# A change to a kernel

A Trainium2 kernel in Tile. Each change is traced through the code before it is run; then its result is given, and at the end why.

## The inputs

From the reference program:

~~~python
D_MODEL = 1024
BATCH = 1
SEQ = 512
DEPTH = 1
BRANCH_WIDTH = D_MODEL
N_BRANCH = 3
EPS = 1e-6
NEG_INF = -1e30
FORCED = 1e4
LRU_WIDTH = BRANCH_WIDTH
LRU_BLOCKS = 8
LRU_BLOCK = LRU_WIDTH // LRU_BLOCKS
CONV_WIDTH = 4
LRU_C = 8.0
NSA_HEADS = 16
NSA_KV_HEADS = 4
NSA_GROUP = NSA_HEADS // NSA_KV_HEADS
NSA_HEAD_DIM = BRANCH_WIDTH // NSA_HEADS
NSA_WIDTH = NSA_HEADS * NSA_HEAD_DIM
CMP_BLOCK = 32
CMP_STRIDE = 16
CMP_HIDDEN = 256
SLC_BLOCK = 64
SLC_TOP_N = 8
SLC_Q_BLOCK = 64
WINDOW = 256
Q_BLOCK = 128
GLA_HEADS = 4
GLA_KEY_WIDTH = D_MODEL // 2
GLA_VALUE_WIDTH = BRANCH_WIDTH
GLA_DK = GLA_KEY_WIDTH // GLA_HEADS
GLA_DV = GLA_VALUE_WIDTH // GLA_HEADS
GLA_GATE_RANK = 16
GLA_TAU = 16.0
GLA_CHUNK = 32
REL_BUCKETS = 32
REL_MAX_EXACT = 16
REL_MAX_DIST = 128
D_FF = -(-8 * D_MODEL // (3 * 256)) * 256
IN_WIDTH = sum(IN_SIZES)
DEPTH_2 = 2
N_MIXERS = 2
SSD_D_INNER = 2 * D_MODEL
SSD_HEAD_DIM = 64
SSD_N_HEADS = SSD_D_INNER // SSD_HEAD_DIM
SSD_N_GROUPS = 4
def setup_inputs(seed=0):
    out = dict(first_inputs(seed))
    for name, value in second_inputs(seed + 1).items():
        if name != "x":
            out[name + "_2"] = value
    return out
def setup_inputs(seed=0):
    import zlib
    import numpy as np
    out = dict(_drawn_inputs(seed))
    spreads = {}
    factors = {'lru_b_gates': 8.0,
     'ssd_conv_b_2': 8.0,
     'ssd_d_2': 8.0,
     'ssd_norm_w_2': 8.0,
     'moe_b_router_group_2': 8.0,
     'moe_b_router_expert_2': 7.078}
    for name, (base, spread) in spreads.items():
        noise = np.random.default_rng([zlib.crc32(name.encode()), seed]).standard_normal(out[name].shape)
        drawn = base * np.exp(spread * noise) if base else spread * noise
        out[name] = jnp.asarray(drawn.astype(out[name].dtype))
    for name, factor in factors.items():
        out[name] = (out[name] * factor).astype(out[name].dtype)
    return out
~~~

## The kernel

This version passes the check below. Parts that the changes do not touch are left out, as marked.

~~~python
import math
from contextlib import ExitStack
import numpy as np
import concourse.bass as bass
import concourse.tile as tile
from concourse import mybir
F = mybir.dt.float32
R = mybir.dt.float32r
BF = mybir.dt.bfloat16
I32 = mybir.dt.int32
AF = mybir.ActivationFunctionType
OP = mybir.AluOpType
# ... lines 13 to 16 left out
D = 1024
# ... lines 18 to 22 left out
class Fill:
    def __init__(self):
        self.q = []
# ... lines 26 to 37 left out
    for _ in range(n):
        next(gen)
        yield
class Scratch:
    def __init__(self, t):
        self.t, self.at = t, 0
    def tile(self, shape, dtype, **kw):
        n = int(np.prod(shape[1:]))
        v = self.t[:shape[0], self.at:self.at + n]
        self.at += n
        return v if len(shape) == 2 else v.rearrange("p (a b) -> p a b", b=shape[-1])
class Cols:
    def __init__(self):
        self.parts, self.at, self.n = [], {}, 0
# ... lines 52 to 55 left out
        self.at[name] = (self.n, a.shape[1])
# ... lines 57 to 60 left out
def make_consts():
# ... lines 62 to 75 left out
    fr = np.float32(500000.0) ** (-np.arange(0, 16, 2, dtype=np.float32) / np.float32(16))
# ... lines 77 to 94 left out
    for i in range(16):
        for t in range(128):
            if cd[i, t] >= 0:
# ... lines 98 to 105 stand in the diff
        self.cst = ctx.enter_context(tc.tile_pool(name="cst", bufs=1))
        self.ps = self.pool(ctx, "ps", space=PSUM)
        cols, c32 = make_consts()
        self.c_at = cols.at
        self.c = self.cst.tile([128, cols.n], F, name="c128")
        nc.sync.dma_start(self.c, a["c128"])
        self.ident = self.cc("ident")
        self.fine = False
        self.half = self.cst.tile([128, 16], F, name="mhalf")
# ... lines 115 to 125 stand in the diff
        return self.c[:, o:o + n]
    def pool(self, st, name, bufs=1, **kw):
        kw.setdefault("reuse_waits", "tile")
        return st.enter_context(self.tc.tile_pool(name=name, bufs=bufs, **kw))
# ... lines 130 to 139 left out
    def row(self, pool, ap, n, name):
        t = pool.tile([128, n], F, name=name)
        self.nc.sync.dma_start(t, bass.AP(tensor=ap.tensor, offset=ap.offset, ap=[[0, 128], [1, n]]))
        return t
    def split(self, raw, hi, lo):
# ... lines 145 to 156 stand in the diff
            nc.sync.dma_start(t[:, :kn, o:o + n],
                              w[r0:r0 + 128 * kn, c0:c0 + n].rearrange("(k p) f -> p k f", p=128))
            o += n
        self.split(t[:, :kn, :o], hi[:, :kn, :o], lo[:, :kn, :o])
        return hi, lo
    def g_fm(self, segs, x, evac, K=8):
        nc = self.nc
        width = sum(n for _, _, n in segs)
        nt = -(-width // 128)
        ps = [None] * nt
        for kc in range(0, K, 4):
            kn = min(4, K - kc)
            hi, lo = self.piece(segs, kc * 128, kn)
            for j in range(nt):
# ... lines 171 to 173 left out
                for k in range(kn):
                    xh, xl = x(kc + k)
                    for i, (w, v) in enumerate(((hi, xh), (hi, xl), (lo, xh))):
# ... lines 177 to 181 left out
    def g_tm(self, segs, x, evac, K=8, wrow=0, tok=lambda v, t: v[:, 128 * t:128 * t + 128]):
# ... lines 183 to 185 left out
        for kc in range(0, K, 4):
            kn = min(4, K - kc)
            hi, lo = self.piece(segs, wrow + kc * 128, kn)
            for t in range(4):
                if kc == 0:
                    ps[t] = self.mm()
                for k in range(kn):
                    xh, xl = x(kc + k)
                    for i, (w, v) in enumerate(((hi, xh), (lo, xh), (hi, xl))):
# ... lines 195 to 199 left out
    def g_out(self, w, x, evac, wrow=0):
        nc = self.nc
        ws = [self.piece([(w, 512 * h, 512)], wrow, 4) for h in range(2)]
        for t in range(4):
            for h in range(2):
                ps = self.mm()
                for k in range(4):
                    xh, xl = x(k)
                    for i, (v, wv) in enumerate(((xh, ws[h][0]), (xh, ws[h][1]), (xl, ws[h][0]))):
                        nc.tensor.matmul(ps, lhsT=v[:, 128 * t:128 * t + 128], rhs=wv[:, k],
                                         start=(k == 0 and i == 0), stop=(k == 3 and i == 2))
# ... lines 211 to 227 stand in the diff
        hi, lo = self.piece2(segs, 0)
        for j in range(-(-width // 128)):
            m = min(128, width - 128 * j)
            ps = self.mm("lin", "lin")
            for k in range(8):
                xh, xl = x(k)
                for i, (w, v) in enumerate(((hi, xh), (hi, xl), (lo, xh))):
# ... lines 235 to 240 left out
    def g_tm2(self, segs, x, evac, tok=lambda v, t: v[:, 128 * t:128 * t + 128]):
        nc = self.nc
        width = sum(n for _, _, n in segs)
        hi, lo = self.piece2(segs, 0)
        for t in range(4):
            ps = self.mm("lin", "lin")
            for k in range(8):
                xh, xl = x(k)
                for i, (w, v) in enumerate(((hi, xh), (lo, xh), (hi, xl))):
# ... lines 250 to 256 left out
        for _ in self.g_fm(*a, **kw):
            pass
    def lin_tm(self, *a, **kw):
        for _ in self.g_tm(*a, **kw):
# ... lines 261 to 264 left out
        self.nc.vector.tensor_scalar(v, ss, scale, eps, op0=OP.mult, op1=OP.add)
# ... lines 266 to 268 left out
    def softplus(self, pool, out, y, n, name):
        nc = self.nc
        t = lambda s: pool.tile([128, n], F, name=name + s)
        ab, z, d, s, s2, p, m = (t(x) for x in ("a", "z", "d", "s", "q", "p", "m"))
        nc.scalar.activation(ab, y, AF.Abs)
        nc.scalar.activation(z, ab, AF.Exp, scale=-1.0)
# ... lines 275 to 306 left out
class Block1:
# ... lines 308 to 320 left out
    def block1_in(self, st, hT):
        nc, a = self.nc, self.a
        with ExitStack() as s2:
            p = self.pool(s2, "in0", bufs=2)
            x = p.tile([128, 4, D], F, name="x0", bufs=1)
            g = p.tile([128, D], F, name="g0", bufs=1)
# ... lines 327 to 331 left out
            for t in range(4):
                j = p.tile([128, D], F, name="j0")
                ss = p.tile([128, 1], F, name="ss0", bufs=4)
                nc.scalar.activation(j, x[:, t], AF.Square, accum_out=ss)
                r = self.rsqrt(p, ss, 1.0 / D, 1e-6, "r0")
                nc.vector.scalar_tensor_tensor(x[:, t], x[:, t], r, g, op0=OP.mult, op1=OP.mult)
                self.transpose_split(x[:, t], hT[0], hT[1], t)
# ... lines 339 to 345 stand in the diff
        sp = p.tile([128, 8], F, name="lamsp")
        self.softplus(p, sp, y, 8, "lamt")
# ... lines 348 to 350 left out
        nc.vector.tensor_scalar(self.m2sp, sp, -2.0, None, op0=OP.mult)
        nc.vector.tensor_scalar(self.m4sp, sp, -4.0, None, op0=OP.mult)
        nc.vector.tensor_scalar(self.hbg, self.v_bg, 0.5, None, op0=OP.mult)
    def lru(self, hT, yd):
        nc, a = self.nc, self.a
        p, q = self.lp, self.lp2
# ... lines 357 to 362 stand in the diff
            nc.gpsimd.memset(xp[:, :3], 0.0)
            nc.scalar.activation(xp[:, 3:], ps, AF.Copy)
            cw = lambda w: self.v_cw[:, w * 8 + n:w * 8 + n + 1]
            xc = q.tile([128, 512], F, name="xc")
            nc.scalar.activation(xc, ps, AF.Identity, bias=self.v_cb[:, n:n + 1], scale=cw(3))
            for w in (2, 1, 0):
                nc.vector.scalar_tensor_tensor(xc, xp[:, w:w + 512], cw(w), xc, op0=OP.mult, op1=OP.add)
            def gates():
                th = []
# ... lines 372 to 378 stand in the diff
                nc.scalar.activation(t, th[0], AF.Tanh, bias=self.m2sp[:, n:n + 1], scale=self.m2sp[:, n:n + 1])
                e = q.tile([128, 512], F, name="e")
                nc.scalar.activation(e, th[0], AF.Exp, bias=self.m4sp[:, n:n + 1], scale=self.m4sp[:, n:n + 1])
                r0 = q.tile([128, 512], F, name="r0", tag="r0")
                nc.vector.tensor_scalar(r0, e, 0.5, 0.5, op0=OP.mult, op1=OP.add)
                nc.vector.scalar_tensor_tensor(e, t, 1.0, r0, op0=OP.subtract, op1=OP.mult)
                nc.vector.scalar_tensor_tensor(w4[:, j], e, 2.0, r0, op0=OP.add, op1=OP.mult)
                nc.vector.scalar_tensor_tensor(a4[:, j], t, 1.0, w4[:, j], op0=OP.add, op1=OP.mult)
                nc.vector.scalar_tensor_tensor(u4[:, j], th[1], 1.0, xc, op0=OP.add, op1=OP.mult)
                nc.gpsimd.tensor_tensor(u4[:, j], u4[:, j], w4[:, j], op=OP.mult)
            later.append(gates)
# ... lines 390 to 397 left out
        def tail(hf, T):
            t4, w4, a4, u4, g4 = T
            nc.scalar.activation(t4, t4, AF.Sqrt, scale=-0.25)
            for j in range(4):
                u = u4[:, j]
                nc.gpsimd.tensor_tensor(u, u, t4[:, j], op=OP.mult)
                h = q.tile([128, 512], F, name="h", tag="r0")
# ... lines 405 to 428 left out
    def nsa_tables(self, st, q):
        nc, a = self.nc, self.a
        p = self.np0 = self.pool(st, "nsa0", side="right")
        self.kcH = p.tile([128, 4, 32], R, name="kcH")
        self.kcL = p.tile([128, 4, 32], R, name="kcL")
        self.vc = p.tile([32, 4, 128], R, name="vc")
# ... lines 435 to 442 left out
        nc.sync.dma_start(t31, bass.AP(tensor=r31.tensor, offset=r31.offset, ap=[[0, 32], [1, 16]]))
        nc.vector.tensor_tensor(tb, tb, t31, op=OP.subtract)
# ... lines 445 to 454 left out
        nc.gpsimd.memset(self.cb[:, :, 0:15], 0.0)
# ... lines 456 to 463 stand in the diff
        self.nsa_bias(0, lambda h: self.ring[h][:, 256:512])
    def cmp_setup(self, st):
# ... lines 466 to 486 left out
            yield from self.g_fm2([(self.a["w_in"][0], 3072 + 256 * ty, 256)], x, ev)
# ... lines 488 to 494 stand in the diff
            ph = self.mm("ph", "lg")
            for j in range(16):
                nc.tensor.matmul(ph[:, 0:155], lhsT=w1[j // 8][:, j % 8, 128 * m:128 * m + 128],
# ... lines 498 to 542 left out
    def nsa_q(self, g, x):
        Q = self.nQ[g] = self.ngp.tile([128, 4, 512], R, name="Q", bufs=2)
        nc = self.nc
        H, L = (slice(0, 64), slice(64, 128))[::1 - 2 * (g % 2)]
        def ev(j, ps):
            for h in range(2):
                s = ps[64 * h:64 * h + 64]
                hi = Q[H, 2 * j + h]
# ... lines 551 to 588 left out
    def nsa_bias(self, g, dst):
# ... lines 590 to 593 left out
    def nsa_cmp(self, g):
        nc, sp = self.nc, self.nsp
        Q = self.nQ[g]
        H = slice(64 * (g % 2), 64 * (g % 2) + 64)
        pc = self.mm("pc", "lg")
# ... lines 599 to 621 left out
    def nsa_a(self, g, b, ty, out):
        nc, sp = self.nc, self.nsp
        Q, (KH, KL) = self.nQ[g], self.nK[g]
        H = slice(64 * (g % 2), 64 * (g % 2) + 64)
# ... lines 626 to 636 left out
        for h in range(4):
            at = h % per * n
# ... lines 639 to 662 left out
    def nsa_pv(self, O, src, V, first, last, n=128):
        nc, tp = self.nc, self.ntp
        pt = self.tp()
        for h in range(4):
            nc.tensor.transpose(pt[:n, 128 * h:128 * h + 128], src(h), self.ident)
        ph = tp.tile([128, 512], R, name="ph")[:n]
        pl = tp.tile([128, 512], R, name="pl")[:n]
# ... lines 670 to 672 left out
    def nsa_c(self, g, b, ty, A, C, yd):
        nc, sp = self.nc, self.nsp
        S = A
        V = self.nV[g]
        if ty == 0:
            self.nO = self.acc("O")
            order = [(kb, kb) for kb in range(b + 1)]
        elif b == 0:
            order = [(0, 0)]
        else:
            order = [(0, b - 1), (1, b)] + ([(2, b - 2)] if b >= 2 else [])
        O = self.nO
        for i, (pos, kb) in enumerate(order):
            self.nsa_pv(O, lambda h: S[h][:, 128 * pos:128 * pos + 128], V[:, kb, ty], ty == 0 and i == 0, False)
            yield
        if ty == 0:
            return
# ... lines 690 to 696 stand in the diff
                          y.rearrange("p (h q) -> p h q", h=4))
        yield
    def nsa(self, x, yd, fills):
        steps = [(g, b, ty) for g in range(4) for b in range(4) for ty in range(2)]
# ... lines 701 to 707 stand in the diff
        for n, (g, b, ty) in enumerate(steps):
            if n % 8 == 0:
# ... lines 710 to 714 left out
            if n < 31:
                if n % 8 == 1 and g < 3:
                    self.nsa_bias(g + 1, lambda h: bias[:, h])
                if n % 8 == 7:
                    fill.flush()
                    for h in range(4):
                        (nc.scalar.copy if h % 2 else nc.gpsimd.tensor_copy)(self.ring[h][:, 256:512], bias[:, h])
                after = self.nsa_a(*steps[n + 1], nxt)
            hp = lambda: self.tc.high_priority(offset=0)
# ... lines 724 to 766 left out
    def gla_head(self, h, yd):
        nc, p, q = self.nc, self.gp2, self.gp3
        qk, v, og = self.gT[h]
        ss = p.tile([128, 4], F, name="gss")
# ... lines 771 to 774 left out
        nc.scalar.activation(la, pg, AF.Abs, bias=self.v_ba[:, h:h + 1])
        nc.scalar.activation(la, la, AF.Exp, scale=-1.0)
        nc.scalar.activation(la, la, AF.Ln, bias=1.0)
# ... lines 778 to 803 left out
        at = self.mm("at", "lg")
# ... lines 805 to 834 left out
        st = None
# ... lines 836 to 866 left out
    def gla(self, x, yd, proj, extra):
        fill = Fill()
        for h in range(4):
# ... lines 870 to 874 left out
            for _ in self.gla_head(h, yd):
# ... lines 876 to 879 left out
    def merge_gates(self, hT, b, p, th, lin, cols):
        nc = self.nc
        for c in range(1024 // cols):
            def ev(j, ps):
                t = p.tile([128, 512], F, name="mth", bufs=8)
                th.append(t)
# ... lines 886 to 888 left out
    def merge_branch(self, b, yd, acc, p, th, mh):
        nc, a = self.nc, self.a
# ... lines 891 to 897 stand in the diff
            def ev(j, ps):
                o = acc[:, 4 * c + j]
                t = th[4 * c + j]
# ... lines 901 to 905 left out
                if b == 2:
                    hi, lo = mh[0][:, 4 * c + j], mh[1][:, 4 * c + j]
                    nc.scalar.activation(hi, o, AF.Copy, scale=0.5)
                    nc.vector.scalar_tensor_tensor(lo, o, 0.5, hi, op0=OP.mult, op1=OP.subtract)
            self.lin_fm([(a["w_branch"][0, b], 512 * c, 512)], lambda k: (yh[:, k], yl[:, k]), ev)
    def norm_add(self, p, o, ss, g, x, name, t):
        nc = self.nc
# ... lines 913 to 920 stand in the diff
            p = self.pool(s2, "out1", bufs=2)
            o = p.tile([128, 4, D], F, name="o1", bufs=1)
            ss = p.tile([128, 8], F, name="o1ss", bufs=1)
            s2_ = p.tile([128, 4], F, name="h2ss", bufs=1)
            g1 = self.row(p, a["norm_g"][0, 1], D, "g1")
            g2 = self.row(p, a["norm_g"][0, 2], D, "g2")
            xs = a["x"][0].rearrange("(t p) f -> p t f", p=128)
            for t in range(4):
                nc.sync.dma_start(x1[:, t], xs[:, t])
            for h in range(2):
                def ev(t, ps):
                    sl = slice(512 * h, 512 * h + 512)
                    nc.scalar.activation(o[:, t, sl], ps, AF.Copy)
# ... lines 934 to 940 stand in the diff
                        nc.vector.scalar_tensor_tensor(o[:, t], x1[:, t], r, g2, op0=OP.mult, op1=OP.mult)
# ... lines 942 to 944 left out
    def ffn(self, hT, x1):
        nc, a = self.nc, self.a
        w1, w2 = a["w_ffn_in"][0], a["w_ffn_out"][0]
# ... lines 948 to 954 stand in the diff
                H = {}
                for c in range(c0, c1):
                    sg = [None] * 2
                    def ev(j, ps):
# ... lines 959 to 962 left out
                        else:
                            t = sg[j - 2]
                            nc.vector.tensor_tensor(t, t, ps, op=OP.mult)
                            hi = p.tile([128, 512], R, name="hh", bufs=14)
                            lo = p.tile([128, 512], R, name="hl", bufs=14)
                            nc.scalar.activation(hi, t, AF.Copy, scale=0.5)
                            nc.vector.scalar_tensor_tensor(lo, t, 0.5, hi, op0=OP.mult, op1=OP.subtract)
                            H[2 * (c - c0) + j - 2] = (hi, lo)
# ... lines 971 to 977 stand in the diff
                        nc.vector.tensor_tensor(w, ps, w, op=OP.add)
# ... lines 979 to 985 stand in the diff
        tc = self.tc
        yd = [tc.dram_tile([8, 128, 512], F, name=f"yd{i}") for i in range(3)]
        with ExitStack() as s1:
            hp = self.pool(s1, "hT")
            hT = [hp.tile([128, 8, 512], R, name=f"hT{i}") for i in range(2)]
            x = lambda k: (hT[0][:, k], hT[1][:, k])
            self.b1_setup(s1)
            th = []
            with ExitStack() as sb, ExitStack() as sr, ExitStack() as sc:
# ... lines 995 to 1008 left out
                with ExitStack() as s2:
# ... lines 1010 to 1012 left out
                    gh = self.pool(s2, "glah", bufs=1)
# ... lines 1014 to 1027 stand in the diff
                        for _ in self.cmp_hidden(1):
                            fill.step(1)
# ... lines 1030 to 1034 left out
                        self.ntp = self.pool(s3, "nsat", bufs=2)
                        self.nsp = self.pool(s3, "nsas", side="right")
# ... lines 1037 to 1048 left out
                    rest = self.gla(x, yd[2], lambda h: self.gla_project(h, x, gh[h % 2]),
                                    self.merge_gates(hT, 0, tp, th, self.g_fm2, 256))
                    rest.flush()
                sb.close()
                self.banks(s1, mm=4)
                with ExitStack() as s2:
                    mp = self.pool(s2, "mrg1")
                    mh = [mp.tile([128, 8, 512], R, name=f"mh{i}") for i in range(2)]
                    with ExitStack() as s3:
                        p = self.pool(s3, "mrg2", bufs=1)
                        acc = p.tile([128, 8, 512], F, name="macc")
                        for b in range(3):
                            if b:
                                th = []
# ... lines 1063 to 1067 left out
                    x1 = self.xres.tile([128, 4, D], F, name="x1")
# ... lines 1069 to 1072 left out
class Block2:
    ALPHA = 4.0 ** 0.25
    def layer_norm(self, p, x, t, sums, g, b, y, j):
# ... lines 1076 to 1079 left out
        ss = p.tile([128, 1], F, name="lnss", bufs=4)
# ... lines 1081 to 1086 left out
    def ssd(self, x):
        nc, a, tc = self.nc, self.a, self.tc
        w = a["ssd_w_in_2"][0]
        with ExitStack() as st:
# ... lines 1091 to 1113 left out
            def ev_dt(j, ps):
# ... lines 1115 to 1128 left out
                pc = self.tp()
# ... lines 1130 to 1174 left out
            def prep(g, c):
# ... lines 1176 to 1179 left out
                src = csd[8 * g:8 * g + 8, cl]
# ... lines 1181 to 1202 left out
            def main(g, c, pre, state, y):
                xsT, BT, CT, Bt = B[g]
                csB, xs, xr, t = pre
                hs = slice(8 * g, 8 * g + 8)
                cl = slice(128 * c, 128 * c + 128)
# ... lines 1208 to 1223 left out
                for e in range(8):
                    nc.tensor.matmul(yd[:, 64 * e:64 * e + 64], lhsT=csB[:, e], rhs=xr[:, 64 * e:64 * e + 64],
# ... lines 1226 to 1233 stand in the diff
                def ev_z(t, ps):
                    z = q.tile([128, 512], F, name="zt", tag="zt", bufs=1)
# ... lines 1236 to 1238 left out
                    ss = q.tile([128, 1], F, name="yss", bufs=4)
                    nc.scalar.activation(z, y[:, t], AF.Square, accum_out=ss)
                    r = self.rsqrt(q, ss, 1.0 / 512.0, 1e-5, "yr")
                    nc.vector.scalar_tensor_tensor(y[:, t], y[:, t], r, nwr, op0=OP.mult, op1=OP.mult)
                yield from self.g_tm([(w, 512 * g, 512)], xx, ev_z)
            def finish(g, y):
                for t in range(4):
                    c = slice(128 * t, 128 * t + 128)
# ... lines 1247 to 1250 left out
                    nc.scalar.activation(yh[:, :, c], v, AF.Copy)
                    nc.vector.tensor_tensor(yl[:, :, c], v, yh[:, :, c], op=OP.subtract)
# ... lines 1253 to 1290 left out
            rows = q.tile([128, 2, D], F, name="lnrows", tag="xsT")
# ... lines 1292 to 1298 left out
class Attn:
# ... lines 1300 to 1325 left out
    def att(self, x):
        nc, a = self.nc, self.a
        w = a["attn_w_qkv_2"][0]
        with ExitStack() as st:
            self.banks(st, lin=2, lg=2)
            xp = self.pool(st, "xT3")
            xT = [xp.tile([128, 8, 512], R, name=f"xT{i}") for i in range(2)]
# ... lines 1333 to 1337 left out
            p = self.pool(st, "att3")
            cos, sin = self.rope_tables(p, p2)
# ... lines 1340 to 1346 stand in the diff
                self.aT[g] = {}
            fill = Fill()
            fill.add(self.att_qk(0, w, xx, cos, sin), self.att_v(0, w, xx))
            fill.flush()
            for g, nxt in ((0, [self.att_qk(2, w, xx, cos, sin), self.att_v(2, w, xx)]),
# ... lines 1352 to 1355 left out
                for k, (i, h) in enumerate(steps):
# ... lines 1357 to 1368 left out
            for k, (i, h) in enumerate(steps):
                if k == 4:
                    S1 = big("S1", "kT")
                Ss.append(self.att_a(1, i, h, ML[1], None if k < 4 else S1[:, k - 4]))
# ... lines 1373 to 1404 left out
            rows = big("lnrows", "qT", (128, 2, D))
# ... lines 1406 to 1446 left out
        for half in range(2):
# ... lines 1448 to 1451 left out
    def att_a(self, g, i, par, ML, S=None):
# ... lines 1453 to 1456 left out
        k0 = 128 * (i - nk + 1)
# ... lines 1458 to 1532 left out
class Moe:
# ... lines 1534 to 1550 left out
        for n, _ in enumerate(units):
# ... lines 1552 to 1572 left out
    def moe_topk(self, p, ts):
# ... lines 1574 to 1594 left out
        m, ix = [], s4("ix")
# ... lines 1596 to 1606 left out
        g0, g1 = self.gate[0][:, ts], self.gate[1][:, ts]
# ... lines 1608 to 1613 left out
        tt(g1, g0, ex, op=OP.mult)
# ... lines 1615 to 1647 left out
    def moe_spill(self, keep, p):
        nc = self.nc
        tt, ts, stt = nc.vector.tensor_tensor, nc.vector.tensor_scalar, nc.vector.scalar_tensor_tensor
        buf, at = p.tile([128, 1024], F, name="spill", tag="OH"), [0]
# ... lines 1652 to 1660 left out
        st = T(32)
        tt(st, end, nb, op=OP.subtract)
# ... lines 1663 to 1669 left out
        ts(key, key, far, None, op0=OP.subtract)
# ... lines 1671 to 1678 left out
        nc.vector.tensor_reduce(et, cmp, axis=AX.X, op=OP.add)
        ts(et, et, 31.0, None, op0=OP.min)
        self.etab = keep.tile([128, 17], I32, name="etab")
        nc.vector.tensor_copy(self.etab[:, 0:16], et)
        nc.vector.tensor_copy(self.etab[:, 16:17], end[:, 31:32])
    def mload(self, src, t):
# ... lines 1685 to 1720 stand in the diff
        for w in (wg, wu):
            wv = w.rearrange("o (p k) f -> p (o k) f", k=8)
# ... lines 1723 to 1725 left out
    def expert_up(self, piece, XG):
        nc, q = self.nc, self.mq
        sb = []
        for which in range(2):
            ps = self.mm()
            n = 0
            for h in range(2):
                pc = piece()
                for hl in range(2):
                    for k in range(4):
                        nc.tensor.matmul(ps, lhsT=XG(4 * h + k), rhs=pc[hl][:, k], start=(n == 0), stop=(n == 15))
# ... lines 1737 to 1742 left out
            sb.append(s)
        return sb
    def expert_mid(self, sb):
        nc, q = self.nc, self.mq
        pt = self.tp()
        for n, s in enumerate(sb):
# ... lines 1749 to 1751 left out
        th = q.tile([128, 256], F, name="mth")
        nc.scalar.activation(th, pt[:, 0:256], AF.Tanh, scale=0.5)
        nc.vector.scalar_tensor_tensor(th, th, 1.0, pt[:, 0:256], op0=OP.add, op1=OP.mult)
        nc.vector.scalar_tensor_tensor(th, th, 0.5, pt[:, 256:512], op0=OP.mult, op1=OP.mult)
        H = q.tile([128, 4, 2, 64], R, name="H", bufs=2)
        tv = th.rearrange("p (j s) -> p j s", j=4)
        nc.scalar.activation(H[:, :, 0], tv, AF.Copy)
        nc.vector.tensor_tensor(H[:, :, 1], tv, H[:, :, 0], op=OP.subtract)
        return H
    def expert_down(self, piece, H, Y, half, gate):
        nc, q = self.nc, self.mq
        py = [self.mm("py0"), self.mm("py1")]
        for h in range(2):
            pc = piece()
            for k in range(2):
# ... lines 1767 to 1773 stand in the diff
            nc.scalar.activation(ys, py[n][64:128], AF.Copy, scale=gate)
            nc.vector.scalar_tensor_tensor(Y[64 * half:64 * half + 64, 512 * n:512 * n + 512], py[n][0:64], gate, ys,
                                           op0=OP.mult, op1=OP.add)
    def slots_out(self, rows, Y, tok):
        nc, q = self.nc, self.mq
        yy = self.myy.tile([128, 2, D], R, name="yy")
        sel = q.tile([128, 512], R, name="sel", bufs=3)
        nc.vector.tensor_scalar(sel[rows], self.iota[rows], tok[rows], None, op0=OP.is_equal)
        nc.scalar.activation(yy[rows, 0], Y[rows], AF.Copy)
        nc.vector.tensor_tensor(yy[rows, 1], Y[rows], yy[rows, 0], op=OP.subtract)
        return rows, yy, sel
    def combine(self, x, group, alpha=1.0, done=None):
        nc = self.nc
        for t in range(4):
            for h in range(2):
                s = slice(512 * h, 512 * h + 512)
                ps = self.acc("cmb")
                if done is not None:
                    nc.tensor.matmul(ps, lhsT=self.ident, rhs=x[:, t, s], start=True, stop=False)
                n = 0
                for rows, yy, sel in group:
                    for hl in range(2):
                        nc.tensor.matmul(ps, lhsT=sel[rows, 128 * t:128 * t + 128], rhs=yy[rows, hl, s],
                                         start=(n == 0 and done is None), stop=(n == 2 * len(group) - 1))
# ... lines 1798 to 1807 left out
    def moe_overflow(self, i, x, X2, wg, wu, wd):
        nc, tc, q = self.nc, self.tc, self.mq
        n = nc.values_load(self.etab[0:1, 16:17], min_val=0, max_val=15)
        with tc.For_i(0, n) as j:
            e = nc.sync.value_load(self.etab[0:1, bass.ds(j, 1)], min_val=0, max_val=31)
            W = [q.tile([128, 4, 4, 128], R, name="XG", bufs=2) for _ in range(2)]
            eq = [W[0][:, :, 0, 0:64], W[0][:, :, 0, 64:128]]
            OH = W[0][:, :, 1, 0:64]
            for k in range(2):
                nc.vector.tensor_tensor(eq[k], self.cc("sio")[:, None, :].to_broadcast([128, 4, 64]),
                                        self.rk[k][:, :, None].to_broadcast([128, 4, 64]), op=OP.is_equal)
                nc.vector.tensor_scalar(self.rk[k], self.rk[k], 64.0, None, op0=OP.subtract)
            nc.vector.tensor_tensor(OH, eq[0], eq[1], op=OP.add)
            XG = W[1].rearrange("p e k f -> p (e k) f")[:, 0:8]
            for k in range(8):
                ps = self.acc("xg")
                for hl in range(2):
                    for t in range(4):
                        nc.tensor.matmul(ps[:, 64 * hl:64 * hl + 64], lhsT=X2[t][:, hl, k::8], rhs=OH[:, t],
# ... lines 1827 to 1834 left out
            tg = q.tile([128, 2], F, name="otg")
            self.token_gate(tg[0:64, 0:1], tg[0:64, 1:2], ps[0:64, 0:1], ps[0:64, 1:2], ps[0:64, 2:3])
# ... lines 1837 to 1846 stand in the diff
    def token_gate(self, tok, gate, v, gh, gl):
        nc = self.nc
# ... lines 1849 to 1851 left out
    def gather(self, e, X2):
        nc, q = self.nc, self.mq
        OH = q.tile([128, 4, 256], R, name="OH")
# ... lines 1855 to 1859 left out
        for kk in range(2):
            xg = q.tile([128, 4, 4, 128], R, name="XG", bufs=2)
            XG.append(xg)
            for k in range(4):
                ps = self.acc("xg")
                for hl in range(2):
                    for t in range(4):
                        nc.tensor.matmul(ps[:, 256 * hl:256 * hl + 256], lhsT=X2[t][:, hl, 4 * kk + k::8], rhs=OH[:, t],
# ... lines 1868 to 1874 left out
        for pr in range(2):
# ... lines 1876 to 1880 left out
            for u in range(2):
                r = slice(64 * u, 64 * u + 64)
# ... lines 1883 to 1886 left out
        return XG
    def moe(self, x, i, done=None):
# ... lines 1889 to 1896 stand in the diff
            self.msrc, self.mready, self.mcount = [], [], 0
            v = [self.mviews(wg[e:e + 1], wu[e:e + 1], wd[e:e + 1]) for e in range(32)]
            for e in range(33):
                self.msrc += (v[e][:4] if e < 32 else []) + (v[e - 1][4:] if e else [])
# ... lines 1901 to 1913 left out
            with ExitStack() as s1, ExitStack() as sx:
                xp = self.pool(sx, "mx")
                X2 = [xp.tile([128, 2, D], R, name=f"X{t}") for t in range(4)]
# ... lines 1917 to 1919 left out
                nc.gpsimd.tensor_tensor(self.lt16[:, 0], self.cc("le"), self.ident, op=OP.subtract)
                nc.gpsimd.memset(self.lt16[:, 1], 1.0)
                for t in range(4):
                    nc.scalar.activation(X2[t][:, 0], x[:, t], AF.Copy)
                    (nc.gpsimd, nc.vector)[t % 2].tensor_tensor(X2[t][:, 1], x[:, t], X2[t][:, 0], op=OP.subtract)
                self.moe_slots(r, p)
                self.moe_values(r, p)
                self.mzero = p.tile([128, 1], F, name="mzero")
# ... lines 1928 to 1931 left out
                for e in range(33):
# ... lines 1933 to 1943 left out
                    if e < 32:
                        H = self.expert_mid(sb)
# ... lines 1946 to 1955 left out
                    group.append(self.slots_out(slice(0, 128), Y, self.tok[:, c:c + 1]))
# ... lines 1957 to 1960 left out
                rows = self.myy.tile([128, 2, D], F, name="lnrows", tag="yy")
                for n, v in enumerate((a["ln_g_2"][i, 1], a["ln_b_2"][i, 1])):
                    self.bc_row(rows[:, n], v)
                def norm(t):
                    self.layer_norm(q, x, t, self.msum[:, t], rows[:, 0], rows[:, 1],
                                    q.tile([128, D], F, name="lny", tag="OH"), q.tile([128, D], BF, name="lnj", tag="ys"))
                    if done is not None:
# ... lines 1968 to 1973 stand in the diff
        x = self.x
# ... lines 1975 to 1985 left out
def kernel(**inputs):
# ... lines 1987 to 1991 left out
    for name in _INS + ["c128", "c32"]:
        v = cols.array() if name == "c128" else c32 if name == "c32" else np.ascontiguousarray(inputs[name])
        arrays[f"in_{name}_dram"] = v
        aps[name] = nc.dram_tensor(f"in_{name}_dram", v.shape, mybir.dt.from_np(v.dtype), kind="ExternalInput").ap()
    out = nc.dram_tensor("out_0_dram", (1, S, D), F, kind="ExternalOutput").ap()
# ... lines 1997 to 2000 left out
~~~

## The check

Each version is built for the chip and then run in the instruction-level simulator with its race detector on. The run must end, and the outputs must be finite and agree with the reference within bounds. A version can fail by a data race, a semaphore race, a deadlock, NaN or inf, wrong values, a read of memory that it has not written, or a refusal by the build. The simulator fills memory that was never written with NaN and refuses most reads of bytes that still belong to an earlier tile. Tile gives a tile its slot at its first write; tiles of one tag take their slots in the order in which the code first writes them, while other ready work may be reordered; a deadlock over slots is found when the kernel is built.

## Change 1, to the kernel above

~~~diff
--- before.py
+++ after.py
@@ -98,8 +98,30 @@
                 ohc[b[i, t], i, t] = 1.0
     c32 = np.concatenate([oh, np.broadcast_to(neg, (32, 384)), ohc.reshape(32, -1)], 1)
     return c, np.ascontiguousarray(c32, np.float32)
+class Slot:
+    def __init__(self, base, i):
+        pair = lambda name, n, at: [base.in_slot(f"{k}{name}_{i}", i, [128, n], d, 4 * at) for k, d in (("raw", F), ("lo", R))]
+        self.whole = pair("", 2048, 0)
+        self.cut = {c: (pair(f"a{c}", c, 0), pair(f"b{c}", 2048 - c, c)) for c in (1024, 1536)}
+    def rest(self, nc, hi, n, cut):
+        k, f = hi.shape[1:]
+        parts, k0 = [], 0
+        for e, (raw, lo) in zip((nc.vector, nc.gpsimd), self.cut[cut]):
+            raw, lo = (v.rearrange("p (k f) -> p k f", f=f) for v in (raw, lo))
+            k1 = k0 + lo.shape[1]
+            e.tensor_tensor(lo[:, :, :n], raw[:, :, :n], hi[:, k0:k1, :n], op=OP.subtract)
+            parts += [lo[:, i] for i in range(k1 - k0)]
+            k0 = k1
+        return Rows(parts)
+class Rows:
+    def __init__(self, rows):
+        self.rows = rows
+    def __getitem__(self, ix):
+        p, k, f = ix if len(ix) == 3 else (*ix, slice(None))
+        return self.rows[k][p, f]
 class Base:
-    SLOTS = 5
+    SLOTS = 7
+    CUT = 1536
     def __init__(self, ctx, tc, a, out):
         self.ctx, self.tc, self.nc, self.a, self.out = ctx, tc, tc.nc, a, out
         nc = self.nc
@@ -115,11 +137,10 @@
         nc.gpsimd.memset(self.half, -0.5)
         self.ones512 = self.cst.tile([128, 128], F, name="ones")
         nc.vector.memset(self.ones512, 1.0)
-        at = -(-nc.sbuf_base // 32) * 32
-        nc.alloc_sbuf_tensor("wring", [128, self.SLOTS * 2048], F)
-        self.slots = [[nc.alloc_sbuf_tensor_at(f"{n}{i}", [128, 2048], d, offset=at + 8192 * i).ap()
-                       for n, d in (("wraw", F), ("wlo", R))] for i in range(self.SLOTS)]
-        self.nslot = 0
+        self.slot0 = -(-nc.sbuf_base // 32) * 32
+        nc.alloc_sbuf_tensor("slots", [128, self.SLOTS * 2048], F)
+        self.slots = [Slot(self, i) for i in range(self.SLOTS)]
+        self.order, self.at = range(5), 0
         self.wsp = self.pool(ctx, "wsp", bufs=2)
     def cc(self, name):
         o, n = self.c_at[name]
@@ -145,12 +166,14 @@
         nc = self.nc
         nc.scalar.activation(hi, raw, AF.Copy)
         nc.vector.tensor_tensor(lo, raw, hi, op=OP.subtract)
-    def wslot(self, k):
-        self.nslot += 1
-        return [v.rearrange("p (k f) -> p k f", k=k) for v in self.slots[self.nslot % self.SLOTS]]
+    def in_slot(self, name, i, shape, dtype, at=0):
+        return self.nc.alloc_sbuf_tensor_at(name, shape, dtype, offset=self.slot0 + 8192 * i + at).ap()
+    def wslot(self):
+        self.at += 1
+        return self.slots[self.order[self.at % len(self.order)]]
     def piece(self, segs, r0, kn):
         nc = self.nc
-        t, lo = self.wslot(4)
+        t, lo = (v.rearrange("p (k f) -> p k f", k=4) for v in self.wslot().whole)
         hi = self.wsp.tile([128, 4, 512], R, name="whi")
         o = 0
         for w, c0, n in segs:
@@ -211,17 +234,15 @@
                 evac(t, h, ps)
                 yield
     def piece2(self, segs, r0):
-        t, lo = self.wslot(8)
+        slot = self.wslot()
+        t = slot.whole[0].rearrange("p (k f) -> p k f", k=8)
         hi = self.wsp.tile([128, 8, 256], R, name="whi")
         o = 0
         for w, c0, n in segs:
             self.nc.sync.dma_start(t[:, :, o:o + n], w[r0:r0 + 1024, c0:c0 + n].rearrange("(k p) f -> p k f", p=128))
             o += n
-        nc = self.nc
-        nc.scalar.activation(hi[:, :, :o], t[:, :, :o], AF.Copy)
-        for e, k in ((nc.vector, slice(0, 5)), (nc.gpsimd, slice(5, 8))):
-            e.tensor_tensor(lo[:, k, :o], t[:, k, :o], hi[:, k, :o], op=OP.subtract)
-        return hi, lo
+        self.nc.scalar.activation(hi[:, :, :o], t[:, :, :o], AF.Copy)
+        return hi, slot.rest(self.nc, hi, o, self.CUT)
     def g_fm2(self, segs, x, evac):
         nc = self.nc
         width = sum(n for _, _, n in segs)
@@ -339,7 +360,7 @@
     def lru_setup(self, st):
         nc, a = self.nc, self.a
         p = self.lp = self.pool(st, "lru1")
-        self.lru_w = p.tile([128, 16, 128], F, name="lru_w")
+        self.lru_w = self.in_slot("lru_w", 5, [128, 16, 128], F)
         nc.sync.dma_start(self.lru_w, a["lru_w_gates"][0].rearrange("g n c e -> c (g n) e"))
         y = p.tile([128, 8], F, name="lamn")
         nc.vector.tensor_scalar(y, self.v_lam, -1.0, None, op0=OP.mult)
@@ -357,6 +378,7 @@
         w_in = a["w_in"][0]
         x = lambda k: (hT[0][:, k], hT[1][:, k])
         later = []
+        tanhs = self.in_slot("tanhs", 6, [128, 4, 512], F)
         def conv(n, j, T, ps):
             t4, w4, a4, u4, g4 = T
             xp = q.tile([128, 515], F, name="xp")
@@ -372,7 +394,7 @@
                 for g in range(2):
                     pg = self.mm("pg", "lg")
                     nc.tensor.matmul(pg, lhsT=self.lru_w[:, g * 8 + n], rhs=xc, start=True, stop=True)
-                    h = q.tile([128, 512], F, name=f"th{g}")
+                    h = tanhs[:, 2 * (n % 2) + g]
                     nc.scalar.activation(h, pg, AF.Tanh, bias=self.hbg[:, g * 8 + n:g * 8 + n + 1], scale=0.5)
                     th.append(h)
                 t = t4[:, j]
@@ -456,8 +478,9 @@
         nc.gpsimd.memset(self.cb[:, :, 31:56], BIG)
         nc.vector.tensor_tensor(self.cb[:, :, 15:31], ps[:, :256].rearrange("p (c h) -> p h c", h=16),
                                 self.cc("cmask")[:, None, :].to_broadcast([128, 16, 16]), op=OP.add)
-    def nsa_ring(self, p):
-        self.ring = [p.tile([128, 640], F, name=f"ring{i}") for i in range(4)]
+    def nsa_ring(self):
+        r = self.in_slot("nsa_ring", 5, [128, 4, 640], F)
+        self.ring = [r[:, i] for i in range(4)]
         for r in self.ring:
             self.nc.gpsimd.memset(r[:, 0:256], 0.0)
             self.nc.gpsimd.tensor_copy(r[:, 512:640], self.cc("wmask"))
@@ -488,7 +511,7 @@
     def cmp_hidden(self, ty):
         nc, a, q = self.nc, self.a, self.cq
         hid = q.tile([128, 2, 4, 31], F, name=f"hid{ty}")
-        w1 = [self.wslot(8)[0] for _ in range(2)]
+        w1 = [self.wslot().whole[0].rearrange("p (k f) -> p k f", k=8) for _ in range(2)]
         for jh in range(2):
             nc.sync.dma_start(w1[jh], a["cmp_w1"][0, ty, 1024 * jh:1024 * jh + 1024].rearrange("(j p) f -> p j f", p=128))
         for m in range(2):
@@ -690,7 +713,7 @@
         self.nsa_pv(O, lambda h: C[:, b, h], self.vc[:, g], False, True, 32)
         t = sp.tile([64, 512], F, name="yt")
         nc.scalar.activation(t, O[64:128], AF.Copy)
-        y = sp.tile([64, 512], F, name="yb")
+        y = self.ny
         nc.scalar.activation(y, O[0:64], AF.Copy)
         nc.gpsimd.tensor_tensor(y, y, t, op=OP.add)
         nc.sync.dma_start(yd[2 * g:2 * g + 2, :, 128 * b:128 * b + 128].rearrange("f (e d) q -> d (f e) q", d=64),
@@ -701,7 +724,8 @@
         fill = Fill()
         nxt = []
         nc = self.nc
-        bias = self.ntp.tile([128, 4, 256], F, name="bias", bufs=1)
+        bias = self.in_slot("nsa_bias", 5, [128, 4, 256], F, 10240)
+        self.ny = self.in_slot("nsa_y", 5, [64, 512], F, 14336)
         C = self.nsa_cmp(0)
         for _ in self.nsa_a(*steps[0], nxt):
             pass
@@ -891,7 +915,7 @@
         yh = p.tile([128, 8, 512], R, name="yh")
         yl = p.tile([128, 8, 512], R, name="yl")
         for k in range(2):
-            t = self.wslot(4)[0]
+            t = self.wslot().whole[0].rearrange("p (k f) -> p k f", k=4)
             nc.sync.dma_start(t, yd[4 * k:4 * k + 4].rearrange("k p t -> p k t"))
             self.split(t, yh[:, 4 * k:4 * k + 4], yl[:, 4 * k:4 * k + 4])
         for c in range(2):
@@ -913,8 +937,8 @@
         s = p.tile([128, 1], F, name=name + "s", bufs=4)
         nc.vector.tensor_tensor(s, ss[:, 2 * t:2 * t + 1], ss[:, 2 * t + 1:2 * t + 2], op=OP.add)
         r = self.rsqrt(p, s, 1.0 / D, 1e-6, name)
-        nc.vector.scalar_tensor_tensor(o[:, t], o[:, t], r, g, op0=OP.mult, op1=OP.mult)
-        nc.vector.tensor_tensor(x[:, t], x[:, t], o[:, t], op=OP.add)
+        nc.vector.scalar_tensor_tensor(o, o, r, g, op0=OP.mult, op1=OP.mult)
+        nc.vector.tensor_tensor(x[:, t], x[:, t], o, op=OP.add)
     def block1_out(self, mh, x1, hT):
         nc, a = self.nc, self.a
         with ExitStack() as s2:
@@ -934,7 +958,7 @@
                     j = p.tile([128, 512], F, name="j1")
                     nc.scalar.activation(j, ps, AF.Square, accum_out=ss[:, 2 * t + h:2 * t + h + 1])
                     if h == 1:
-                        self.norm_add(p, o, ss, g1, x1, "n1", t)
+                        self.norm_add(p, o[:, t], ss, g1, x1, "n1", t)
                         jj = p.tile([128, D], F, name="jj")
                         nc.scalar.activation(jj, x1[:, t], AF.Square, accum_out=s2_[:, t:t + 1])
                         r = self.rsqrt(p, s2_[:, t:t + 1], 1.0 / D, 1e-6, "n2")
@@ -948,7 +972,7 @@
         x = lambda k: (hT[0][:, k], hT[1][:, k])
         with ExitStack() as s2:
             p = self.pool(s2, "ffn", bufs=2)
-            o = p.tile([128, 4, D], F, name="o2", bufs=1)
+            o = [v[:, t] for v in (self.in_slot(f"o2_{i}", 5 + i, [128, 2, D], F) for i in range(2)) for t in range(2)]
             ss = p.tile([128, 8], F, name="o2ss", bufs=1)
             g3 = self.row(p, a["norm_g"][0, 3], D, "g3")
             for part, (c0, c1) in enumerate(((0, 6), (6, 11))):
@@ -971,7 +995,7 @@
                     self.lin_fm([(w1, 256 * c, 256), (w1, 2816 + 256 * c, 256)], x, ev)
                 for h in range(2):
                     def ev(t, ps):
-                        w = o[:, t, 512 * h:512 * h + 512]
+                        w = o[t][:, 512 * h:512 * h + 512]
                         if part == 0:
                             nc.scalar.activation(w, ps, AF.Copy)
                             return
@@ -979,7 +1003,7 @@
                         j = p.tile([128, 512], F, name="j2")
                         nc.scalar.activation(j, w, AF.Square, accum_out=ss[:, 2 * t + h:2 * t + h + 1])
                         if h == 1:
-                            self.norm_add(p, o, ss, g3, x1, "n3", t)
+                            self.norm_add(p, o[t], ss, g3, x1, "n3", t)
                     self.lin_tm([(w2, 512 * h, 512)], lambda k: H[k], ev, K=2 * (c1 - c0), wrow=256 * c0)
     def block1(self, st):
         nc = self.nc
@@ -1014,14 +1038,13 @@
                     with ExitStack() as s3:
                         self.ngp = self.pool(s3, "nsag")
                         self.nQ, self.nK, self.nV = {}, {}, {}
-                        rp = self.pool(s3, "nsar")
                         fill = Fill()
                         fill.add(self.nsa_q(0, x))
                         fill.step(2)
                         for _ in self.cmp_hidden(0):
                             fill.step(1)
                         fill.flush()
-                        self.nsa_ring(rp)
+                        self.nsa_ring()
                         fill.add(self.nsa_q(1, x))
                         fill.step(2)
                         self.cmp_out(0)
@@ -1226,8 +1249,7 @@
                                      start=True, stop=True)
                 nc.vector.tensor_tensor(y[:, c], yd, t, op=OP.add)
                 return sn
-            yh = p.tile([128, 4, 512], R, name="yh")
-            yl = p.tile([128, 4, 512], R, name="yl")
+            yh, yl = (self.in_slot(n, 5 + i, [128, 4, 512], R) for i, n in enumerate(("ssd_yh", "ssd_yl")))
             def zgate(g, y):
                 nwr = q.tile([128, 512], F, name="nwr", bufs=1)
                 self.bc_row(nwr, a["ssd_norm_w_2"][0, 512 * g:512 * g + 512])
@@ -1340,7 +1362,7 @@
             self.aT = {}
             xx = lambda k: (xT[0][:, k], xT[1][:, k])
             big = lambda name, tag, shape=(128, 4, 512), dt=F: self.ap1.tile(list(shape), dt, name=name, tag=tag)
-            u = [p.tile([128, 4, 512], F, name="u0"), None, p.tile([128, 4, 512], F, name="u2")]
+            u = [self.in_slot("u0", 5, [128, 4, 512], F), None, self.in_slot("u2", 6, [128, 4, 512], F)]
             ML = [p.tile([128, 4, 2, 8], F, name=f"ml{g}") for g in range(3)]
             steps = [(i, h) for i in range(4) for h in range(2)]
             for g in (0, 2, 1):
@@ -1685,36 +1707,33 @@
         self.nc.sync.dma_start(t.rearrange("p (k f) -> p k f", k=src.shape[1]), src)
     def mprefetch(self, n):
         while self.msrc and len(self.mready) < n:
-            c = self.mcount
+            if 7 <= self.mcount < 9:
+                t = self.myy.tile([128, 2048], F, name="mraw", tag="yy")
+                self.mready.append((t, None))
+            else:
+                slot = self.wslot()
+                t = slot.whole[0]
+                self.mready.append((t, slot))
             self.mcount += 1
-            lo = None
-            if 6 <= c < 9:
-                t = self.myy.tile([128, 2048], F, name="mraw", tag="yy")
-            elif (c if c < 6 else c - 9) % 6 == 5:
-                t = self.mext.tile([128, 2048], F, name="mraw")
-            else:
-                t, lo = (v[:, 0] for v in self.wslot(1))
-            src = self.msrc.pop(0)
-            self.mload(src, t)
-            self.mready.append((t, lo, src.shape[1]))
+            self.mload(self.msrc.pop(0), t)
     def mpiece(self):
         self.mprefetch(1)
         return self.msplit(*self.mready.pop(0))
-    def msplit(self, t, lo, ne):
-        nc = self.nc
-        hi = (self.wsp, self.mhi)[self.nsplit % 3 == 2].tile([128, 2048], R, name="whi")
+    def msplit(self, t, slot):
+        nc = self.nc
+        hi = (self.wsp, self.mhi)[self.nsplit % 3 == 2].tile([128, 4, 512], R, name="whi")
         self.nsplit += 1
-        if lo is None:
-            lo = self.mlo.tile([128, 2048], R, name="mlo")
+        tv = t.rearrange("p (k f) -> p k f", k=4)
         if self.mzero is None:
-            nc.scalar.activation(hi, t, AF.Copy)
+            nc.scalar.activation(hi, tv, AF.Copy)
         else:
-            nc.scalar.activation(hi, t, AF.Identity, bias=self.mzero)
-        c = 1216
-        nc.vector.tensor_tensor(lo[:, :c], t[:, :c], hi[:, :c], op=OP.subtract)
-        nc.gpsimd.tensor_tensor(lo[:, c:], t[:, c:], hi[:, c:], op=OP.subtract)
-        v = lambda z: z.rearrange("p (k f) -> p k f", k=ne)
-        return v(hi), v(lo)
+            nc.scalar.activation(hi, tv, AF.Identity, bias=self.mzero)
+        if slot is not None:
+            return hi, slot.rest(nc, hi, 512, 1536)
+        lo = self.myy.tile([128, 4, 512], R, name="mlo", tag="yy")
+        for e, k in ((nc.vector, slice(0, 2)), (nc.gpsimd, slice(2, 4))):
+            e.tensor_tensor(lo[:, k], tv[:, k], hi[:, k], op=OP.subtract)
+        return hi, lo
     @staticmethod
     def mviews(wg, wu, wd):
         r = []
@@ -1767,7 +1786,7 @@
                 for hl in range(2):
                     for n in range(2):
                         nc.tensor.matmul(py[n], lhsT=H[:, 2 * h + k].rearrange("p h s -> p (h s)"),
-                                         rhs=pc[hl][:, k, 512 * n:512 * n + 512],
+                                         rhs=pc[hl][:, 2 * k + n],
                                          start=(h == 0 and k == 0 and hl == 0), stop=(h == 1 and k == 1 and hl == 1))
         for n in range(2):
             ys = q.tile([128, 512], F, name="ys")[0:64]
@@ -1837,10 +1856,9 @@
             Y = q.tile([128, D], F, name="oY", tag="OH")
             src = self.mviews(wg[bass.ds(e, 1)], wu[bass.ds(e, 1)], wd[bass.ds(e, 1)])
             def piece():
-                s = src.pop(0)
-                t, lo = (v[:, 0] for v in self.wslot(1))
-                self.mload(s, t)
-                return self.msplit(t, lo, s.shape[1])
+                slot = self.wslot()
+                self.mload(src.pop(0), slot.whole[0])
+                return self.msplit(slot.whole[0], slot)
             self.expert_down(piece, self.expert_mid(self.expert_up(piece, lambda k: XG[:, k])), Y, 0, tg[0:64, 1:2])
             for _ in self.combine(x, [self.slots_out(slice(0, 64), Y, tg[:, 0:1])]):
                 pass
@@ -1889,8 +1907,7 @@
         nc, a, tc = self.nc, self.a, self.tc
         wg, wu, wd = a["moe_w_gate_2"][i], a["moe_w_up_2"][i], a["moe_w_down_2"][i]
         with ExitStack() as st:
-            self.mext = self.pool(st, "mext")
-            self.mlo = self.pool(st, "mlo")
+            self.order = range(self.SLOTS)
             self.mhi = self.pool(st, "mhi")
             self.myy = self.pool(st, "myy", bufs=3)
             self.nsplit = 0
@@ -1968,6 +1985,7 @@
                         done(t)
                 for _ in self.combine(x, last, 1.0, norm):
                     pass
+            self.order = range(5)
 class Kernel(Base, Block1, Block2, Attn, Moe):
     def run(self):
         self.block1(self.ctx)
~~~

### Trace

1. Hunks in the diff's order.
- `Slot`/`Rows`: per slot, `raw_i`/`lo_i` [128,2048] plus new names `rawa{c}_i`, `loa{c}_i`, `rawb{c}_i`, `lob{c}_i` over the same bytes, c = 1024, 1536. `SLOTS` 5→7, `CUT` 1536.
- `__init__`: ring of 7×8192 bytes; `order = range(5)`.
- `in_slot`, `wslot`, `piece`: `piece` uses `.whole`.
- `piece2`: DMA into `whole[0]`, subtract through `slot.rest`.
- `lru_w` to slot 5; `tanhs` to slot 6, index `2*(n%2)+g`.
- `nsa_ring` to slot 5, offset 0; `nsa_bias` at 10240; `nsa_y` at 14336.
- `cmp_hidden`, `merge_branch`: `.whole[0]` views.
- `norm_add` takes a slice; the ffn `o` moves to slots 5, 6.
- Pool `nsar` removed.
- SSD `yh`, `yl` and attention `u0`, `u2` to slots 5, 6.
- `mprefetch`/`msplit`: pools `mext`, `mlo` removed; `mraw` and `mlo` on tag `yy`; `slot.rest(nc, hi, 512, 1536)`.
- `expert_down`: rhs `pc[hl][:, 2*k+n]`; the overflow `piece` uses a slot.
- `moe`: `order` is 7 slots inside, 5 afterwards.

2. Geometry of the cut views. `pair(name, n, at)` passes byte offset `4 * at`. For c = 1536, part a is 1536 elements at byte 0 (6144 bytes) and part b is 512 elements at byte 6144, ending at 8192. In `piece2`, `f` = 256: a gives 6 rows (k0 = 0, k1 = 6) on VectorE, b gives 2 rows (6 to 8) on GpSimd. The DMA layout `p (k f)` with k = 8 puts row 6 at element 1536, which is b's start. In `msplit`, `f` = 512: 3 rows and 1 row, row 3 at element 1536. `Rows[:, k]` returns `rows[k][:, :]`. The addresses match the old layout. All three GpSimd operands are in SBUF, and an `R` output from GpSimd stood in the removed line `e.tensor_tensor(lo[:, k, :o], ...)` with the same dtypes.

3. Who writes `rawa1536_i` and `rawb1536_i` before they are read? The writer in `piece2` is `self.nc.sync.dma_start(t[:, :, o:o + n], ...)` with `t = slot.whole[0].rearrange(...)`, the tensor `raw_i`. The ScalarE copy `activation(hi[:, :, :o], t[:, :, :o], AF.Copy)` also reads `raw_i`. The subtract is `e.tensor_tensor(lo[:, :, :n], raw[:, :, :n], hi[:, k0:k1, :n], ...)` where `raw` comes from `self.cut[cut]`, a separate tensor made by its own `alloc_sbuf_tensor_at`. No line in the diff writes any `cut` raw tensor: they occur only as the first input of that subtract.

4. Does the old code establish such a read as acceptable? It had two names per slot. `wraw` was written by DMA and read as `wraw`; `wlo` was written by the subtract and read as `wlo` by the matmuls. Each read went through the name that last wrote the bytes; the aliasing involved only overwrites. The new subtract is the first read of bytes through a tensor that never wrote them. At that moment the bytes of the slot belong to `raw_i`, and `rawa1536_i` has no write in its history. The check refuses most reads of memory that a tensor has not written or that still belongs to another one. The first call of `piece2` (through `g_fm2`) executes this read on every schedule, over the first `n` columns of six rows of 256.

5. Is that read also unordered with the DMA? The subtract reads `hi`, which the ScalarE copy writes after reading `t`, which waits for the DMA. The chain DMA → copy → subtract holds through `hi` even if the names are tracked apart. The write of `loa` over the raw bytes likewise follows the copy's read through `hi`. So no race stands in front of the finding of step 4. The `lo` parts are read by the matmuls under the names that wrote them.

6. Packing of slots 5 and 6 in NSA. `nsa_ring` is 4×640×4 = 10240 bytes, 0 to 10240; `nsa_bias` 4×256×4 = 4096, 10240 to 14336; `nsa_y` 512×4 = 2048, 14336 to 16384, the end of slot 6. The three are disjoint and inside the 57344-byte allocation. `nsa_y` is written by `activation(y, O[0:64], AF.Copy)` before its reads, and `bias[:, h]` is handed to `nsa_bias` at `n % 8 == 1` before the copies at `n % 8 == 7`. Ring columns 0:256, 256:512 and 512:640 each have a writer in `nsa_ring`.

7. LRU against NSA. `lru_w` (16×128×4 = 8192) shares slot 5 with the ring, and `tanhs` (8192) shares slot 6. If `lru` were still emitting gates after `self.nsa_ring()`, the weights would be overwritten. The lines that place `lru` in `block1` are left out. Within `gates`, `h` is written and `th[0]`, `th[1]` are read in the same closure: n = 0 uses rows 0, 1; n = 3 rows 2, 3; n = 7 rows 2, 3, each written first.

8. FFN, SSD, attention. `o` lists `o2_0[:,0]`, `o2_0[:,1]`, `o2_1[:,0]`, `o2_1[:,1]`, each tensor 2×1024×4 = 8192 bytes; part 0 writes both halves by `activation(w, ps, AF.Copy)` before part 1 adds. `norm_add` gets `o[:, t]` or `o[t]`, both [128,1024]. `yh`, `yl`, `u0`, `u2` are 8192 bytes each. During these phases `order` is `range(5)`, so `wslot` stays on slots 0 to 4; `self.order = range(5)` at the end of `moe` restores that before attention.

9. MoE index. A down piece had view k = 2, f = 1024, read at `[k, 512n:512n+512]`, flat element 1024k + 512n. The new row `2*k+n` of 512 starts at 512(2k+n), the same element; (1,1) gives row 3 = 1536, part b. Up pieces keep `pc[hl][:, k]`, k in 0..3. `msplit` repeats the read of step 3 through `slot.rest`, later in the run.

10. MoE slots. Counts 0 to 6 take the seven ring slots, counts 7 and 8 take two of the three `yy` buffers. The `mlo` of count 7 takes the third; its subtracts release the first `mraw`, and the `mlo` of count 8 takes that one. No cycle shows among these lines; the prefetch depth and the first `slots_out` position are in lines left out. All `yy` tiles are 8192 bytes.

11. Space. The fixed ring grows by 16384 bytes per partition. Removed: 8192 plus the `th` tiles in LRU, 10240 + 4096 + 2048 in NSA, 16384 each in FFN, SSD, attention and MoE (`mext`, `mlo`). The merge and output phases of block 1 lose nothing, and their total cannot be formed from the printed pools.

12. Weighing. Indices, offsets and dtypes agree with the old layout, and the order of the new subtract is held through `hi`. The fault certain on every schedule is step 4: the first `piece2` reads `rawa1536_i`, which nothing wrote under that name, while the bytes belong to `raw_i`. A space refusal or an LRU/NSA overlap is possible but rests on unseen lines. The forecast is that the build succeeds and the simulator stops at that subtract with a read of unwritten or foreign memory.

Verdict before the run: it reads memory that it has not written, or goes out of bounds (chance of passing: 27 in 100).

### Result

The version read memory that it had not written, or went out of bounds.

~~~text
RuntimeError: Attempt to read data for sbuf tensor rawb1536_1_85 (id: 28) accessed memory that's potentially conflicting with
  - raw_1_77 (line 170, 
~~~

## Trying a fix

Step 4 found it: the cut message refuses rawb1536_1_85 (id 28) because of raw_1_77, slot 1's DMA target; line 170 belongs to raw_1. Only the part differs, b instead of a. Reading through whole[0] inside rest repairs both callers, piece2 and msplit, and keeps the split results.

~~~diff
--- before.py
+++ after.py
@@ -101,14 +101,15 @@
 class Slot:
     def __init__(self, base, i):
-        pair = lambda name, n, at: [base.in_slot(f"{k}{name}_{i}", i, [128, n], d, 4 * at) for k, d in (("raw", F), ("lo", R))]
-        self.whole = pair("", 2048, 0)
-        self.cut = {c: (pair(f"a{c}", c, 0), pair(f"b{c}", 2048 - c, c)) for c in (1024, 1536)}
+        low = lambda name, n, at: base.in_slot(f"lo{name}_{i}", i, [128, n], R, 4 * at)
+        self.whole = [base.in_slot(f"raw_{i}", i, [128, 2048], F), low("", 2048, 0)]
+        self.cut = {c: (low(f"a{c}", c, 0), low(f"b{c}", 2048 - c, c)) for c in (1024, 1536)}
     def rest(self, nc, hi, n, cut):
         k, f = hi.shape[1:]
         parts, k0 = [], 0
-        for e, (raw, lo) in zip((nc.vector, nc.gpsimd), self.cut[cut]):
-            raw, lo = (v.rearrange("p (k f) -> p k f", f=f) for v in (raw, lo))
+        raw = self.whole[0].rearrange("p (k f) -> p k f", f=f)
+        for e, lo in zip((nc.vector, nc.gpsimd), self.cut[cut]):
+            lo = lo.rearrange("p (k f) -> p k f", f=f)
             k1 = k0 + lo.shape[1]
-            e.tensor_tensor(lo[:, :, :n], raw[:, :, :n], hi[:, k0:k1, :n], op=OP.subtract)
+            e.tensor_tensor(lo[:, :, :n], raw[:, k0:k1, :n], hi[:, k0:k1, :n], op=OP.subtract)
             parts += [lo[:, i] for i in range(k1 - k0)]
             k0 = k1
~~~

Each subtract now reads the name that the DMA wrote and writes only its own rows, so neither engine takes the other's input; the passing kernel relied on the same partial overwrite of wraw by wlo. No space is added. The first fault may have hidden an overlap of lru_w with the NSA ring, resting on left-out lines, but a pass remains more likely. Chance of passing: 70 in 100.

The patched version passed the check.

The pass confirms that reading through `whole[0]` satisfies the check in `piece2` and `msplit`. By the code it quiets the check rather than changing the work: engines and bytes stay as they were, with `hi` already holding the subtract behind the DMA. The split results stay. No printed line shows another such read. The patched version was not run on a chip.

## Why change 1 failed

The rule comes from the message and the check: most reads through a tensor are refused while their bytes belong to another tensor. The old kernel also aliased `wraw` and `wlo`, but each read used the name that last wrote.

For this read only the checker objects, by the code: the addresses are right, and the subtract follows the DMA through `hi` (DMA, ScalarE copy, subtract).

The trace in hindsight. Steps 3 and 4 decided it. Step 12 is false in the name: "that subtract", reading `rawa1536_i` on VectorE, is not where the simulator stopped; the refused read was of part b, on GpSimd. The failing version reached the simulator, so its build settled the space doubt of step 11 and the slot-cycle doubt of step 10. The doubt of step 7 rested on left-out lines; the patched version keeps the placements in slots 5 and 6 and passed the check.

To carry over. When a change adds hand-placed tensors over bytes that another tensor already covers, check for each read that the last write to those bytes went through the same tensor name. To pass this check, splitting a buffer under new names requires, for most reads, either splitting the write that fills it under those names too, or keeping its reads on the name that was written.
